# A change to a kernel

A Trainium2 kernel in raw Bass. Each change is traced through the code before it is run; then its result is given, and at the end why.

## The inputs

From the reference program:

~~~python
D_MODEL = 1024
BATCH = 1
SEQ = 512
DEPTH = 2
N_MIXERS = 4
HEAD_DIM = 64
N_HEADS = D_MODEL // HEAD_DIM
SWA_KV_HEADS = 4
SWA_WINDOW = 128
SWA_BLOCK = 128
NSA_KV_GROUPS = 2
NSA_CMP_LEN = 32
NSA_CMP_STRIDE = 16
NSA_SEL_LEN = 64
NSA_TOPK = 8
NSA_WINDOW = 512
NSA_QBLOCK = 64
NSA_FORCE_BONUS = 1.0e4
GLA_HEADS = 4
GLA_DK = D_MODEL // 2
GLA_DV = D_MODEL
GLA_GATE_RANK = 16
GLA_TAU = 16.0
GLA_CHUNK = 64
POOL_WINDOWS = (2, 4, 8, 16)
POOL_GROUP = D_MODEL // 4
MEM_LEN = 256
XATTN_HEADS = 4
FFN_DIM = 2816
DN_ALPHA = (2 * DEPTH) ** 0.25
DN_BETA = (8 * DEPTH) ** -0.25
LN_EPS = 1e-5
NEG_INF = -1e30
SWA_IN = N_HEADS * HEAD_DIM + 2 * SWA_KV_HEADS * HEAD_DIM
NSA_IN = N_HEADS * HEAD_DIM + 6 * NSA_KV_GROUPS * HEAD_DIM + 3 * N_HEADS
GLA_IN = 2 * GLA_DK + 2 * GLA_DV + GLA_GATE_RANK
kernel_name = 'hybrid_interleaved_deepnorm_macaron_block'
~~~

The reference program's inputs, by name, type and shape:

~~~text
x: float32 [1, 512, 1024]
mem: float32 [1, 256, 1024]
ln_g: float32 [2, 4, 1024]
ln_b: float32 [2, 4, 1024]
ffn1_w_gate: float32 [2, 1024, 2816]
ffn1_w_up: float32 [2, 1024, 2816]
ffn1_w_down: float32 [2, 2816, 1024]
ffn2_w_gate: float32 [2, 1024, 2816]
ffn2_w_up: float32 [2, 1024, 2816]
ffn2_w_down: float32 [2, 2816, 1024]
xattn_w_q: float32 [2, 1024, 1024]
xattn_w_kv: float32 [2, 1024, 2048]
xattn_w_o: float32 [2, 1024, 1024]
swa_w_in: float32 [1, 1024, 1536]
swa_sinks: float32 [1, 16]
swa_w_out: float32 [1, 1024, 1024]
nsa_w_in: float32 [1, 1024, 1840]
nsa_cmp_pos: float32 [1, 2, 32, 64]
nsa_cmp_w1: float32 [1, 2, 32, 64, 64]
nsa_cmp_w2: float32 [1, 2, 64, 64]
nsa_w_out: float32 [1, 1024, 1024]
gla_w_in: float32 [0, 1024, 3088]
gla_w_gate2: float32 [0, 16, 512]
gla_b_gate: float32 [0, 512]
gla_norm_g: float32 [0, 256]
gla_w_out: float32 [0, 1024, 1024]
pool_w: float32 [0, 4, 256, 256]
pool_scale: float32 [0, 1024]
~~~

## The kernel

This version passes the check below. Parts that the changes do not touch are left out, as marked.

~~~python
from contextlib import ExitStack
import numpy as np
import concourse.bass as bass
from concourse import mybir
ALU = mybir.AluOpType
ACT = mybir.ActivationFunctionType
AX = mybir.AxisListType
F32 = mybir.dt.float32
F32R = mybir.dt.float32r
I32 = mybir.dt.int32
P = 128
D = 1024
KC = D // P
SEQ = 512
NT = SEQ // P
# ... lines 16 to 20 left out
NPAIR = sum(FPARTS)
# ... lines 22 to 42 left out
S_BANK = (4, 5, 6)
# ... lines 44 to 47 left out
def head_pairs(kind):
    if kind == "swa":
# ... lines 50 to 55 left out
        self.kind, self.layer, self.ln = kind, layer, ln
# ... lines 57 to 61 left out
class Unit:
    def __init__(self, n, p, half, br, g, idx, i, width):
        self.n, self.p, self.half, self.br, self.g, self.idx, self.i, self.width = n, p, half, br, g, idx, i, width
class Turn:
    def __init__(self, m, p, br, g, parts, at, need):
        self.m, self.p, self.br, self.g, self.parts, self.at, self.need = m, p, br, g, parts, at, need
class Mixer:
    BEHIND = 2
    def __init__(self, kind):
        self.kind, self.pairs = kind, head_pairs(kind)
        lag = 6 if kind == "swa" else 7
        self.units, self.turns, self.values, self.base = [], [], [], []
        g = 0
        for p in range(8):
            self.base.append(len(self.units))
            first = len(self.values)
            for br in (("swa",) if kind == "swa" else ("sel", "cmp", "win")):
# ... lines 79 to 85 stand in the diff
                    i = NT - 1 - idx // 2
                    width = P * (i + 1 if br != "swa" else min(i + 1, 2))
                    self.units.append(Unit(n0 + idx, p, idx % 2, br, g, idx, i, width))
                for j in (3, 2, 1, 0):
                    need = n0 + 7 - 2 * j
                    whole = len(self.queries(j)) <= 2
                    for parts in ([[(0, j), (1, j)]] if whole else [[(0, j)], [(1, j)]]):
                        late = parts[0][0] if j == 0 and not whole else 0
                        self.turn(p, br, g, parts, need + lag + late, need)
                mine = [t for t in self.turns if t.g == g]
                for tiles in (((3, 2), (1, 0)) if br == "swa" else ((3, 2), (1,), (0,))):
                    self.values.append([t for t in mine if t.parts[0][1] in tiles])
                g += 1
            self.values[first:] = sorted(self.values[first:], key=lambda v: v[-1].at)
        self.base.append(len(self.units))
        self.turns.sort(key=lambda t: (t.at, t.m))
        for m, t in enumerate(self.turns):
            t.m = m
        self.n = len(self.units)
        self.end = max(t.at for t in self.turns) + self.BEHIND + 3
        self.after = [v[-1].at + self.BEHIND for v in self.values]
    def turn(self, p, br, g, parts, at, need):
        self.turns.append(Turn(len(self.turns), p, br, g, parts, at, need))
    def on_act(self, m):
        return self.kind == "nsa" and m % 2 == 0
    def copies(self, m):
        return sum(self.on_act(k) == self.on_act(m) for k in range(m + 1))
    def value_of(self, m):
        return [v for v, turns in enumerate(self.values) if any(t.m == m for t in turns)][0]
    def first_value(self, p):
        return min(v for v, turns in enumerate(self.values) if turns[0].p == p)
    def last_value(self, p):
        return max(v for v, turns in enumerate(self.values) if turns[0].p == p)
    def reciprocals(self, u):
        return sum(v.br == "cmp" or v.idx % 2 for v in self.units[:u.n + 1]) + (u.br != "cmp" and u.idx % 2 == 0)
# ... lines 121 to 127 stand in the diff
        out = []
# ... lines 129 to 141 stand in the diff
    return ["ks0", "ks1", "q0", "v0", "v1"] if kind == "swa" else ["kc", "vc", "ks", "kw", "q0", "vs", "vw", "gl"]
def plan():
    stages, sizes = [], []
    def slab(n=KC):
        sizes.append(n)
        return len(sizes) - 1
    fills = 0
    by_dve = [0]
    for ln in range(NLN):
        layer, which = divmod(ln, 4)
        kind = ("ffn", ("swa", "nsa")[layer % 2], "x", "ffn")[which]
# ... lines 153 to 174 left out
def build(nc, io):
    stages, sizes, by_dve = plan()
    total = len(sizes)
    with ExitStack() as ctx:
# ... lines 179 to 194 left out
        rf = sb("rf", [P, 4096])
        with nc.sbuf_tensor("pt", [P, 4, SEQ], F32R) as pt:
            pass
        pf = sb("pf", [P, 4, SEQ])
        f2 = sb("f2", [P, 4096])
        memv = mv[:].rearrange("p (s i d) -> p s i d", s=2, i=2)
        keys = mv[:].rearrange("p (s g k) -> p s g k", s=2, g=4)
        mem_hi = ra[:, 0:2048].rearrange("p (k m) -> p k m", k=KC)
        mem_lo = ra[:, 2048:4096].rearrange("p (k m) -> p k m", k=KC)
        kcmp = ra[:, 3840:3968].rearrange("p (s g n) -> p s g n", s=2, g=2)
        vcmp = rf[:, 3968:4096]
        gated = [f2[:, 512 * i:512 * (i + 1)] for i in range(2)]
        hidden = [f2[:, 1024 + 512 * i:1536 + 512 * i] for i in range(2)]
        dsum, qsum = f2[:, 0:512], f2[:, 512:1024]
        square = [f2[:, 1024 + 512 * i:1536 + 512 * i] for i in range(2)]
# ... lines 210 to 216 stand in the diff
        prob = [a[:, 1280 * i:1280 * (i + 1)] for a in (flat, rf) for i in range(3)]
        scmp = flat[:, 3840:4096]
        stack = [flat[:, 1280 + 1056 * n:1280 + 1056 * (n + 1)] for n in range(2)]
        probx = [flat[:, 1024 * i:1024 * (i + 1)].rearrange("p (i m) -> p i m", i=NT) for i in range(2)]
        lng = sb("lng", [P, NLN, KC])
# ... lines 222 to 224 left out
        ident = sb("ident", [P, P])
        sinks = sb("sinks", [P, HEADS])
        nsinks = sb("nsinks", [P, HEADS])
        dist = sb("dist", [P, 896])
        eps = sb("eps", [P, 1])
        gates = sb("gates", [P, NT, 48])
# ... lines 231 to 234 left out
        dist_i = f2[:, 0:896].bitcast(I32)
        negm, sums, rinv = (small[:, 32 * i:32 * (i + 1)] for i in range(3))
        m8, s8, r8, q8 = (small[:, 96 + 8 * i:104 + 8 * i] for i in range(4))
        msq4, var4, std4, rstd4 = (small[:, 128 + 4 * i:132 + 4 * i] for i in range(4))
        cst = small[:, 148:150]
        one = small[:, 150:151]
# ... lines 241 to 244 left out
        bank = [ctx.enter_context(nc.psum_tensor(f"bank{i}", [P, 512], F32)) for i in range(8)]
# ... lines 246 to 288 left out
        for st in stages:
            if st.kind == "ffn":
                names = ("gated", "hidden", "hhi", "hlo")
            elif st.kind == "x":
                names = ("qhi", "qlo", "s", "nm", "p", "rinv", "pn", "t", "hi", "lo", "pv", "ohi", "olo")
            else:
                names = ("khi", "klo", "vhi", "vlo", "qhi", "qlo", "s", "add", "p", "rinv", "pn", "t", "ta", "td",
                         "pv", "ohi", "olo", "chain")
                if st.kind == "nsa":
                    names += ("stk", "stk2", "c1", "bsb", "hsum", "gelu", "c2", "chi", "clo", "gexp", "gate",
                              "zero", "post")
            st.sem = {k: sem(f"{k}_{st.ln}") for k in names}
        mixers = {k: Mixer(k) for k in ("swa", "nsa")}
# ... lines 302 to 315 left out
        def out_reads(st, part, j):
            before = sum(KC * (len(s.out) - 1) + 1 for s in stages[:st.ln])
            return before + KC * part + j + 1
        def prob_at(M, u):
            if M.kind == "swa":
                return 257 * u.i - P * (u.i > 0) + 1
            return P * u.i * (u.i + 1) // 2
        def scores_at(M, u):
            return sS[u.half if M.kind == "swa" else u.n % 3]
        def prob_of(u):
            return prob[(2 * u.g + u.half) % 6]
        def x_load(engine, g):
            c = slice(X_PARTS[g], X_PARTS[g + 1])
# ... lines 329 to 346 left out
        def _(pool):
            at = [0]
            def feed(upto):
                while at[0] <= min(upto, total - 1):
                    s, n = at[0], sizes[at[0]]
                    at[0] += 1
# ... lines 353 to 357 left out
            pool.memset(ident[:], 0.0).then_inc(pool_set, 1)
# ... lines 359 to 362 left out
            pool.iota(dist_i[:, 0:512], [[1, 512]], base=-384, channel_multiplier=-1).then_inc(iota_done, 1)
            pool.iota(dist_i[:, 512:640].rearrange("p (i n) -> p i n", i=NT), [[-128, NT], [16, 32]], base=0,
                      channel_multiplier=-1).then_inc(iota_done, 1)
            pool.iota(dist_i[:, 640:896], [[1, 256]], base=-128, channel_multiplier=-1).then_inc(iota_done, 1)
            pool.wait_ge(pool_set, 5)
            pool.affine_select(out=ident[:], in_=ident[:], compare_op=ALU.not_equal, fill=1.0, base=0,
                               pattern=[[-1, P]], channel_multiplier=1).then_inc(pool_set, 1)
            def masks():
                pool.wait_ge(dist_f, 3)
                pool.affine_select(out=dist[:, 0:512], in_=dist[:, 0:512], compare_op=ALU.is_ge, fill=MASKED, base=384,
                                   pattern=[[-1, 512]], channel_multiplier=1).then_inc(dist_ready, 1)
                cd = dist[:, 512:640].rearrange("p (i n) -> p i n", i=NT)
                pool.affine_select(out=cd, in_=cd, compare_op=ALU.is_ge, fill=MASKED, base=-31,
                                   pattern=[[128, NT], [-16, 32]], channel_multiplier=1).then_inc(dist_ready, 1)
                pool.affine_select(out=dist[:, 640:896], in_=dist[:, 640:896], compare_op=ALU.is_ge, fill=MASKED,
                                   base=128, pattern=[[-1, 256]], channel_multiplier=1).then_inc(dist_ready, 1)
                pool.wait_ge(dist_ready, 3)
                pool.affine_select(out=dist[:, 640:896], in_=dist[:, 640:896], compare_op=ALU.is_ge, fill=MASKED,
                                   base=-1, pattern=[[1, 256]], channel_multiplier=-1).then_inc(dist_ready, 1)
                pool.wait_ge(consts_in, 64)
                pool.tensor_scalar(nsinks[:], sinks[:], -1.0, None, ALU.mult).then_inc(sinks_neg, 1)
            def base(st, j):
                pool.tensor_tensor(t[:, j, :], x_hi[:, j, :].bitcast(F32), x_lo[:, j, :].bitcast(F32),
                                   ALU.add).then_inc(base_in, 1)
            def ffn(st):
                for part in range(len(FPARTS)):
                    for n, (gate, up) in enumerate(st.up[part]):
# ... lines 390 to 394 left out
                        if part == 0 and st.ln - 1 not in KEEPS and st.ln and n >= 2 and n < 6:
                            if n == 2:
                                pool.wait_ge(x_ready, KC * (st.ln + 1))
                            base(st, 2 * (n - 2))
                            base(st, 2 * (n - 2) + 1)
                    for s in st.out[part]:
                        feed(s + 3)
            def out_bases(st, scratch, count, load=None):
# ... lines 403 to 405 left out
                for j in range(KC):
                    base(st, j)
# ... lines 408 to 414 left out
                pool.wait_ge(mem_hi_ready, n)
                pool.tensor_tensor(mem_lo, mem_raw, mem_hi.bitcast(F32), ALU.subtract).then_inc(mem_lo_ready, 1)
            def mixer(st):
                z, M = st.sem, mixers[st.kind]
                order = kv_order(st.kind)
                if st.kind == "nsa":
                    pool.wait_ge(slab_done, st.slab[order[0]])
                    pool.memset(kcmp.bitcast(F32), 0.0).then_inc(z["zero"], 1)
                    pool.memset(vcmp, 0.0).then_inc(z["zero"], 1)
# ... lines 424 to 430 stand in the diff
                feed(st.slab["q1"] + 1)
                for n in range(M.n + 1):
                    for p, k in M.q_chunks(n):
                        if k == 6:
                            feed(st.slab[f"q{p}"] + 3 if p < 7 else st.out[0][0] + 2)
                    if n == 0:
                        continue
# ... lines 438 to 446 stand in the diff
                    c = 8 * (u.g % 4) + u.idx
                    if st.kind == "swa":
                        pool.tensor_scalar(pr, pr, rinv[:, c:c + 1], one, ALU.mult, ALU.mult).then_inc(z["pn"], 1)
                    else:
                        col = 16 * (1 if u.br == "sel" else 2) + 2 * u.p + u.half
                        pool.tensor_scalar(pr, pr, rinv[:, c:c + 1], gates[:, u.i, col:col + 1], ALU.mult,
                                           ALU.mult).then_inc(z["pn"], 1)
                out_bases(st, z["t"], len(M.turns), 2 if st.kind == "swa" else 3)
            def cross(st):
                z = st.sem
                ahead = [st.slab["q6"], st.out[0][0], st.out[0][2], st.out[0][3]]
                for h in range(4):
                    feed(ahead[h])
                    for i in range(NT):
                        if i % 2 == 0:
                            pool.wait_ge(z["rinv"], 2 * h + i // 2 + 1)
                        c = 4 * (h % 4) + i
                        pool.tensor_scalar(probx[h % 2][:, i, :], probx[h % 2][:, i, :], rinv[:, c:c + 1], one,
                                           ALU.mult, ALU.mult).then_inc(z["pn"], 1)
# ... lines 466 to 494 left out
        def _(act):
            at = [0]
            def feed(upto):
                while at[0] <= min(upto, total - 1):
                    s, n = at[0], sizes[at[0]]
# ... lines 500 to 502 left out
                    act.activation(w_hi[:, slot(s), 0:n * P], w_raw[:, s % RAW, 0:n * P], ACT.Copy).then_inc(hi_ready, 1)
                    at[0] += 1
# ... lines 505 to 508 left out
            for k in range(KC):
                act.wait_ge(x_in[(0, 1, 2, 2, 3, 3, 4, 4)[k]], 16)
                act.activation(x_hi[:, k, :], t[:, k, :], ACT.Copy).then_inc(xhi_ready, 1)
# ... lines 512 to 520 left out
            def memory_round(n):
                act.wait_ge(mem_in, 16 * n)
                act.activation(mem_hi, mem_raw, ACT.Copy).then_inc(mem_hi_ready, 1)
            def ffn(st):
# ... lines 525 to 533 left out
                def hi(n, pair):
                    act.wait_ge(z["hidden"], pair + 1)
                    act.activation(h_hi[:, n, :], hidden[pair % 2], ACT.Copy).then_inc(z["hhi"], 1)
# ... lines 537 to 552 left out
            def square_chunk(st, j):
                n0 = KC * st.ln
                if j == 2:
                    act.activation(scratch1, eps[:, 0:1], ACT.Sqrt).then_inc(root_ready, 1)
                act.wait_ge(dev, n0 + j + 1)
# ... lines 558 to 560 left out
            def norm(st):
                n0 = KC * st.ln
                done = [0]
                def fill(upto):
                    while done[0] < min(upto, len(st.fill)):
# ... lines 566 to 568 left out
                        if c < KC:
                            act.activation(memk[:, 0, c:c + len(ss), :].rearrange("p c m -> p (c m)"),
                                           b[:, 0:MEM * len(ss)], ACT.Copy).then_inc(fill_hi, 1)
                        else:
                            f = P * (c - KC)
                            act.activation(memv[:, 0, :, f:f + 256], b[:].rearrange("p (i d) -> p i d", i=2),
                                           ACT.Copy).then_inc(fill_hi, 1)
# ... lines 576 to 584 left out
                if st is final:
                    act.wait_ge(cent, n0 + 1)
                    act.activation(mean_sb, bank[B_MEAN][:], ACT.Copy).then_inc(mean_here, 1)
                fill(1)
                ahead(0)
                for j in range(KC):
                    act.wait_ge(scaled, n0 + j + 1)
# ... lines 592 to 614 left out
            def turned(st, M, n):
                z = st.sem
                for tn in M.turns:
                    if tn.at == n and M.on_act(tn.m):
                        w = M.turn_width(tn)
                        act.wait_ge(z["t"], tn.m + 1)
                        if tn.m >= 4:
                            act.wait_ge(z["pv"], M.value_of(tn.m - 4) + 1)
                        act.activation(pf[:, tn.m % 4, 0:w], bank[T_BANK[tn.m % 2]][:, 0:w], ACT.Copy).then_inc(z["ta"], 1)
            def q_round(st, M, p, b):
                z = st.sem
                for half in range(2):
                    r = slice(64 * half, 64 * half + 64)
                    dst = (h_hi, h_lo)[half]
                    act.activation(dst[r, 6 + p % 2, :], b[r, :], ACT.Copy,
                                   scale=0.125 / slope(M.pairs[p][half])).then_inc(z["qhi"], 1)
            def keys_round(st, g, b):
                r = slice(64 * (g % 2), 64 * (g % 2) + 64)
                for copy in range(2):
                    act.activation(keys[64 * copy:64 * copy + 64, 0, g, :], b[r, :], ACT.Copy).then_inc(st.sem["khi"], 1)
            def mixer(st):
                z, M = st.sem, mixers[st.kind]
                sl = st.slab
                if st.kind == "swa":
                    feed(sl["v1"])
                    for c in range(2):
                        act.wait_ge(slab_done, sl[f"ks{c}"] + 1)
                        for half in range(2):
                            keys_round(st, 2 * c + half, bank[FIRST_BANK[c]])
# ... lines 644 to 647 left out
                    act.activation(vals[:, :, 0:2, :].rearrange("p b i d -> p i b d"),
                                   bank[5][:].rearrange("p (i b d) -> p i b d", i=2, b=2), ACT.Copy).then_inc(z["vhi"], 1)
                    feed(sl["q2"] + 1)
                else:
                    feed(sl["q0"] - 1)
                    for n, name in enumerate(("kc", "vc")):
                        act.wait_ge(slab_done, sl[name] + 1)
                        for g in range(2):
                            act.activation(stack[n][0:64, 512 * g:512 * g + 512],
                                           bank[FIRST_BANK[n]][64 * g:64 * g + 64, :], ACT.Copy).then_inc(z["stk2"], 1)
                    feed(sl["q0"])
                    for n, name in enumerate(("ks", "kw")):
                        act.wait_ge(slab_done, sl[name] + 1)
                        for half in range(2):
                            keys_round(st, 2 * n + half, bank[(4, 5)[n]])
                    feed(sl["vw"])
                    act.wait_ge(slab_done, sl["q0"] + 1)
                    q_round(st, M, 0, bank[6])
                    feed(sl["gl"])
                    for n in range(2):
                        act.wait_ge(z["c1"], n + 1)
                        act.activation(bsb[n][0:64, :], bank[(3, 5)[n]][64:128, 0:66], ACT.Copy).then_inc(z["bsb"], 1)
                    for n in range(2):
# ... lines 671 to 684 stand in the diff
                act.wait_ge(dist_ready, 4)
                for n in range(M.end):
                    for p, k in M.q_chunks(n):
                        if k == 4:
                            feed(sl[f"q{p}"] + 3 if p < 7 else st.out[0][0] + 2)
# ... lines 690 to 696 left out
                    for p in range(8):
                        v = M.last_value(p)
                        if M.after[v] + 1 == n:
                            act.wait_ge(z["pv"], v + 1)
                            act.activation(h_hi[:, p, :], bank[O_BANK[p % 2]][:], ACT.Copy).then_inc(z["ohi"], 1)
                memory_in()
                out_squares(st, 2 if st.kind == "swa" else 3)
            def values_nsa(st, i):
                z = st.sem
                src = bank[(7, 0, 1, 2)[i]]
                if i < NT - 1:
# ... lines 708 to 710 left out
                act.activation(vals[:, :, i, :], src[:, 0:256].rearrange("p (b d) -> p b d", b=2),
                               ACT.Copy).then_inc(z["vhi"], 1)
                act.activation(gates[:, i, :], src[:, 256:304], ACT.Exp, scale=-1.0).then_inc(z["gexp"], 1)
            def exponentials(st, M, u):
                z = st.sem
                act.wait_ge(z["add"], u.n + 1)
                if u.br == "cmp":
# ... lines 718 to 725 stand in the diff
                if u.g >= 3:
                    act.wait_ge(z["t"], max(tn.m for tn in M.turns if tn.g == u.g - 3) + 1)
                at0 = prob_at(M, u)
                c = 8 * (u.g % 4) + u.idx
                sink = int(st.kind == "swa")
                act.activation(prob_of(u)[:, at0 - sink:at0 + u.width], scores_at(M, u)[:, 0:u.width + sink], ACT.Exp,
                               bias=negm[:, c:c + 1], scale=-1.0, accum_out=sums[:, c:c + 1]).then_inc(z["p"], 1)
            def cross(st):
                z, sl = st.sem, st.slab
                def q_copy(c):
# ... lines 736 to 739 left out
                    act.activation(h_hi[:, 4 + 2 * (h % 2) + f, :], b[:], ACT.Copy, scale=1 / 16).then_inc(z["qhi"], 1)
                def turned(h, j):
                    act.wait_ge(z["t"], 2 * h + j + 1)
                    if h:
                        act.wait_ge(z["pv"], 2 * h)
                    act.activation(pt[:, j, :], bank[T_BANK[j]][:], ACT.Copy).then_inc(z["hi"], 1)
                for c in range(4):
                    q_copy(c)
                for h in range(4):
                    for i in range(NT):
# ... lines 750 to 766 left out
                    for f in range(2):
                        act.wait_ge(z["pv"], 2 * h + f + 1)
                        act.activation(h_hi[:, 2 * h + f, :], bank[O_BANK[f]][:], ACT.Copy).then_inc(z["ohi"], 1)
                out_squares(st)
            for st in stages:
# ... lines 772 to 778 left out
                if st.ln == 1:
                    act.dma_start(cpos[:], io["cmp_pos"]).then_inc(cmp_in, 16)
                    act.wait_ge(mem_lo_ready, 2)
                    act.dma_start(f2[:, 2048:4096], io["cmp_w1"]).then_inc(cmp_in, 16)
        @block.vector
        def _(dve):
            dve.wait_ge(iota_done, 3)
            dve.tensor_copy(dist[:, 0:512], dist_i[:, 0:512]).then_inc(dist_f, 1)
            dve.tensor_scalar(dist[:, 512:640], dist_i[:, 512:640], 15.5, None, ALU.add).then_inc(dist_f, 1)
            dve.tensor_copy(dist[:, 640:896], dist_i[:, 640:896]).then_inc(dist_f, 1)
# ... lines 789 to 798 left out
            def out_chunk(st, part, j):
                b = bank[OUT_BANK[j % 3]]
                n0 = KC * st.ln
                parts = len(st.out)
                last = part == parts - 1
# ... lines 804 to 808 left out
                if not last:
                    dve.wait_ge(slab_done, st.out[part][j] + 1)
                    if part == 0:
                        dve.scalar_tensor_tensor(out=tj, in0=tj, scalar=ALPHA, in1=b[:], op0=ALU.mult,
                                                 op1=ALU.add).then_inc(out_free, 1)
                    else:
                        dve.wait_ge(out_free, out_reads(st, part - 1, j))
                        dve.tensor_tensor(tj, tj, b[:], ALU.add).then_inc(out_free, 1)
# ... lines 817 to 819 left out
                if j == 0:
                    dve.wait_ge(slab_done, st.out[part][0] + 1)
                    if part == 0:
                        dve.scalar_tensor_tensor(out=tj, in0=tj, scalar=ALPHA, in1=b[:], op0=ALU.mult,
                                                 op1=ALU.add).then_inc(out_free, 1)
                    else:
                        dve.tensor_tensor(tj, tj, b[:], ALU.add).then_inc(out_free, 1)
# ... lines 827 to 838 left out
                dve.tensor_tensor(tj, tj, b[:], ALU.add).then_inc(dev, 1)
                dve.wait_ge(dev, n0 + j + 1)
                sofar = bank[B_MEAN][:]
                if j == 1:
                    dve.tensor_tensor(sofar, t[:, 0, :], tj, ALU.add).then_inc(dsum_ready, 1)
                else:
                    dve.wait_ge(dsum_ready, 7 * st.ln + j - 1)
                    dve.tensor_tensor(sofar if j < KC - 1 else dsum, sofar, tj, ALU.add).then_inc(dsum_ready, 1)
            def square_sum(st, j):
                dve.wait_ge(sq_ready, KC * st.ln + j + 1)
                sofar = bank[B_RSTD][:]
                if j == 1:
                    dve.tensor_tensor(sofar, square[0], square[1], ALU.add).then_inc(qsum_ready, 1)
                else:
                    dve.wait_ge(qsum_ready, 7 * st.ln + j - 1)
                    dve.tensor_tensor(sofar if j < KC - 1 else qsum, sofar, square[j % 2], ALU.add).then_inc(qsum_ready, 1)
            def norm(st):
                n0 = KC * st.ln
# ... lines 857 to 864 left out
                def scale(j):
                    if st is final and j in LAST:
                        dve.wait_ge(cent_pool, LAST.index(j) + 1)
                    else:
                        dve.wait_ge(cent, n0 + j + 1)
                    dve.scalar_tensor_tensor(out=t[:, j, :], in0=t[:, j, :], scalar=lng[:, st.ln, j:j + 1],
                                             in1=bank[B_RSTD][:], op0=ALU.mult, op1=ALU.mult).then_inc(scaled, 1)
                def lo(j):
                    dve.wait_ge(xhi_ready, KC * (st.ln + 1) + j + 1)
                    dve.wait_ge(scaled, n0 + j + 1)
# ... lines 875 to 913 left out
            def ffn(st):
                z = st.sem
                def hid(part, n, pair):
# ... lines 917 to 921 left out
                    dve.scalar_tensor_tensor(out=hidden[pair % 2], in0=gated[pair % 2], scalar=0.5,
                                             in1=bank[UP_BANK[(2 * pair + 1) % 4]][:], op0=ALU.mult,
                                             op1=ALU.mult).then_inc(z["hidden"], 1)
# ... lines 925 to 938 left out
            def q_rest(st, M, p, b):
                z = st.sem
                for half in range(2):
                    r, other = slice(64 * half, 64 * half + 64), slice(64 - 64 * half, 128 - 64 * half)
                    dst = (h_hi, h_lo)[half]
                    dve.wait_ge(z["qhi"], 2 * p + half + 1)
                    dve.scalar_tensor_tensor(out=dst[other, 6 + p % 2, :], in0=b[r, :],
                                             scalar=0.125 / slope(M.pairs[p][half]),
                                             in1=dst[r, 6 + p % 2, :].bitcast(F32), op0=ALU.mult,
                                             op1=ALU.subtract).then_inc(z["qlo"], 1)
            def keys_rest(st, g, b):
                r = slice(64 * (g % 2), 64 * (g % 2) + 64)
# ... lines 951 to 954 left out
            def mixer(st):
                z, M = st.sem, mixers[st.kind]
                chain = [0]
                def link(ins):
                    chain[0] += 1
                    ins.then_inc(z["chain"], 1)
                    dve.wait_ge(z["chain"], chain[0])
                if st.kind == "swa":
# ... lines 963 to 968 left out
                else:
# ... lines 970 to 974 left out
                    for g in range(4):
                        keys_rest(st, g, bank[(4, 5)[g // 2]])
                    q_rest(st, M, 0, bank[6])
                    for n in range(2):
                        b = bank[(3, 5)[n]]
                        dve.wait_ge(z["bsb"], n + 1)
                        link(dve.tensor_tensor(cst[0:64, n:n + 1], b[0:64, 64:65], bsb[n][0:64, 65:66], ALU.add))
                        if n == 0:
                            dve.wait_ge(z["zero"], 4)
                        hv = hsum[n][0:64, :].rearrange("p (g n) -> p g n", g=2)[:, :, 0:NCMP]
                        av = b[0:64, 0:64].rearrange("p (g n) -> p g n", g=2)[:, :, 0:NCMP]
                        bv = bsb[n][0:64, 0:64].rearrange("p (g n) -> p g n", g=2)[:, :, 1:32]
                        dve.scalar_tensor_tensor(out=hv, in0=av, scalar=cst[0:64, n:n + 1], in1=bv, op0=ALU.add,
                                                 op1=ALU.add).then_inc(z["hsum"], 1)
                    dve.wait_ge(z["chi"], 1)
                    dve.tensor_tensor(kcmp[:, 1, :, 0:NCMP],
                                      bank[4][:, 0:64].rearrange("p (g n) -> p g n", g=2)[:, :, 0:NCMP],
                                      kcmp[:, 0, :, 0:NCMP].bitcast(F32), ALU.subtract).then_inc(z["clo"], 1)
                    dve.wait_ge(z["gexp"], NT)
                    link(dve.tensor_scalar(gates[:], gates[:], 1.0, None, ALU.add))
                    dve.reciprocal(gates[:], gates[:]).then_inc(z["gate"], 1)
                    dve.wait_ge(z["gate"], 1)
                dve.wait_ge(dist_ready, 4)
                if st.kind == "swa":
                    dve.wait_ge(sinks_neg, 1)
# ... lines 1000 to 1015 stand in the diff
                        c = 8 * (u.g % 4) + u.idx - 1
                        dve.reciprocal(rinv[:, c:c + 2], sums[:, c:c + 2]).then_inc(z["rinv"], 1)
                def biased(u):
                    dve.wait_ge(z["s"], u.n + 1)
                    src = bank[S_BANK[u.n % 3]]
                    if u.br == "cmp":
# ... lines 1022 to 1030 stand in the diff
                        s3 = scmp.rearrange("p (c n) -> p c n", n=32)
                        dve.tensor_tensor(s3, s3, m8[:, :, None].to_broadcast([P, 8, 32]),
                                          ALU.subtract).then_inc(z["add"], 1)
                        return
                    ring = 2 if st.kind == "swa" else 3
                    if u.n >= ring:
                        dve.wait_ge(z["p"], u.n - ring + 1)
                    w = u.width
                    h = M.pairs[u.p][u.half]
                    c = 8 * (u.g % 4) + u.idx
                    if u.g >= 4 and u.idx == 0:
                        dve.wait_ge(z["pn"], max(v.n for v in M.units if v.g == u.g - 4) + 1)
                    dst = scores_at(M, u)
                    if st.kind == "swa":
                        bias, first = dist[:, 896 - w:896], nsinks[:, 2 * u.p + u.half:2 * u.p + u.half + 1]
                        if u.idx < 2:
                            link(dve.tensor_copy(dst[:, 0:1], first))
                        dst = dst[:, 1:w + 1]
                    else:
                        bias, first, dst = dist[:, 512 - w:512], 3.0e38, dst[:, 0:w]
                    dve.tensor_tensor_reduce(dst, src[:, 0:w], bias, -slope(h), first, ALU.add, ALU.min,
                                             negm[:, c:c + 1]).then_inc(z["add"], 1)
                for n in range(M.end):
# ... lines 1054 to 1057 left out
                    for tn in M.turns:
                        if tn.at == n and not M.on_act(tn.m):
                            w = M.turn_width(tn)
                            dve.wait_ge(z["t"], tn.m + 1)
                            if tn.m >= 4:
                                dve.wait_ge(z["pv"], M.value_of(tn.m - 4) + 1)
                            dve.tensor_copy(pf[:, tn.m % 4, 0:w], bank[T_BANK[tn.m % 2]][:, 0:w]).then_inc(z["td"], 1)
# ... lines 1065 to 1074 left out
            def cross(st):
                z = st.sem
                def q_rest_x(c):
                    h, f = divmod(c, 2)
                    b = bank[FIRST_BANK[c]] if c < 3 else bank[(7, 6)[c % 2]]
                    at = 4 + 2 * (h % 2) + f
                    dve.wait_ge(z["qhi"], c + 1)
                    dve.scalar_tensor_tensor(out=h_lo[:, at, :], in0=b[:], scalar=1 / 16, in1=h_hi[:, at, :].bitcast(F32),
                                             op0=ALU.mult, op1=ALU.subtract).then_inc(z["qlo"], 1)
                for c in range(4):
                    q_rest_x(c)
                for h in range(4):
                    for v in (2 * h, 2 * h + 1):
                        dve.wait_ge(z["s"], v + 1)
                        c = 2 * v
                        dve.tensor_reduce(negm[:, c:c + 2], bank[(5, 4)[v % 2]][:].rearrange("p (i m) -> p i m", i=2),
                                          AX.X, ALU.max, negate=True).then_inc(z["nm"], 1)
                    for v in (2 * h, 2 * h + 1):
                        dve.wait_ge(z["p"], 2 * v + 2)
                        dve.reciprocal(rinv[:, 2 * v:2 * v + 2], sums[:, 2 * v:2 * v + 2]).then_inc(z["rinv"], 1)
# ... lines 1095 to 1117 left out
        def _(pe):
            def chunk(s, dst, m_hi, m_lo, k, n, moving=SEQ):
                w = slice(k * P, (k + 1) * P)
# ... lines 1121 to 1236 left out
            def norm(st):
# ... lines 1238 to 1242 left out
                for i in range(NT):
# ... lines 1244 to 1247 left out
                for i in range(NT):
# ... lines 1249 to 1255 left out
                for i in range(NT):
                    last = pe.transpose(bank[B_RSTD][:, P * i:P * i + P], rstd4[:, i:i + 1].to_broadcast([P, P]), ident[:])
# ... lines 1258 to 1311 left out
            def scores(st, M, u):
                z = st.sem
                if u.n >= 3:
                    pe.wait_ge(z["add"], u.n - 2)
                elif u.n and st.kind == "swa":
                    pe.wait_ge(z[("vhi", "vlo")[u.n - 1]], 1)
                if u.n == M.base[u.p]:
                    pe.wait_ge(z["qlo"], 2 * u.p + 2)
                dst = bank[S_BANK[u.n % 3]]
                if u.br == "cmp":
# ... lines 1322 to 1330 stand in the diff
                g = {"swa": 2 * (u.p % 2), "sel": 0, "win": 2}[u.br] + u.half
                if u.p < 2 and u.idx < 2:
                    pe.wait_ge(z["klo"], 2 * g + 2)
                ks = slice(P * M.first_key(u.i), P * u.i + P)
                pe.matmul(dst[:, 0:u.width], q, keys[:, 0, g, ks], start=True, stop=False)
# ... lines 1336 to 1338 left out
            def turn(st, M, tn):
                z = st.sem
                pe.wait_ge(z["pn"], tn.need + 1)
                if tn.m >= 2:
                    copied(st, M, tn.m - 2)
                elif st.kind == "swa":
                    pe.wait_ge(z["klo"], 8)
                else:
# ... lines 1347 to 1354 stand in the diff
                for half, j in tn.parts:
                    for i in M.queries(j):
                        v = Unit(0, 0, half, tn.br, tn.g, 0, i, 0)
                        a = prob_at(M, v) + P * (j - M.first_key(i))
                        last = pe.transpose(dst[:, c:c + P], prob_of(v)[:, a:a + P], ident[:])
                        c += P
                last.then_inc(z["t"], 1)
            def values(st, M, v):
                z = st.sem
                turns = M.values[v]
                p = turns[0].p
                dst = bank[O_BANK[p % 2]]
# ... lines 1367 to 1374 stand in the diff
                    pe.wait_ge(z["olo"], p - 1)
                elif begin and p == 0 and st.kind == "swa":
                    pe.wait_ge(z["vhi"], 1)
# ... lines 1378 to 1384 stand in the diff
                    c = 0
                    for half, j in tn.parts:
                        w = P * len(M.queries(j))
                        parts.append((half, j, pf[:, tn.m % 4, c:c + w]))
                        c += w
                for n, (half, j, probs) in enumerate(parts):
                    rows, i0 = slice(64 * half, 64 * half + 64), M.queries(j)[0]
                    o = dst[rows, P * i0:P * (i0 + len(M.queries(j)))]
                    last = pe.matmul(o, vals[:, b, j, rows], probs, start=begin and n < 2, stop=end and n >= len(parts) - 2,
                                     skip_group_check=True)
                last.then_inc(z["pv"], 1)
            def mixer(st):
                z, M, sl = st.sem, mixers[st.kind], st.slab
                if st.kind == "swa":
# ... lines 1399 to 1401 left out
                    for i in range(NT):
# ... lines 1403 to 1405 left out
                else:
# ... lines 1407 to 1422 left out
                    for i in range(NT):
                        last = token_major([sl["vs"], sl["vw"], sl["gl"]], bank[(7, 0, 1, 2)[i]][:, 0:384], i, x_hi,
                                           x_lo, 384)
                        if i == NT - 1:
# ... lines 1427 to 1429 left out
                        if i == 0:
                            pe.wait_ge(z["gelu"], 1)
                            pe.matmul(bank[4][:, 0:64], cw2[0:64, 0:128], ch1[0][0:64, :], start=True,
                                      stop=True).then_inc(z["c2"], 1)
                            pe.wait_ge(z["gelu"], 2)
                            pe.wait_ge(z["qlo"], 2)
# ... lines 1436 to 1442 stand in the diff
                    for p, k in M.q_chunks(n):
                        q_chunk(st, M, p, k)
                    for tn in M.turns:
                        if tn.at == n:
                            turn(st, M, tn)
# ... lines 1448 to 1450 left out
                    if n == M.n:
                        pe.wait_ge(z["add"], M.n)
# ... lines 1453 to 1460 left out
            def cross(st):
# ... lines 1462 to 1468 left out
                def scores_x(h, v):
# ... lines 1470 to 1474 left out
                    for i in range(2):
                        r = slice(P * (2 * (v % 2) + i), P * (2 * (v % 2) + i) + P)
                        o = b[:, MEM * i:MEM * i + MEM]
                        for f in range(2):
                            at = 4 + 2 * (h % 2) + f
                            c = 2 * h + f
                            pe.matmul(o, h_hi[:, at, r], memk[:, 0, c, :], start=f == 0, stop=False)
                            pe.matmul(o, h_lo[:, at, r], memk[:, 0, c, :], start=False, stop=False)
                            last = pe.matmul(o, h_hi[:, at, r], memk[:, 1, c, :], start=False, stop=f == 1)
                    last.then_inc(z["s"], 1)
                def turn_x(h, j):
                    pe.wait_ge(z["pn"], 4 * h + 4)
# ... lines 1487 to 1490 left out
                    for i in range(NT):
                        last = pe.transpose(bank[T_BANK[j]][:, P * i:P * i + P], probx[h % 2][:, i, P * j:P * j + P],
                                            ident[:])
                    last.then_inc(z["t"], 1)
                def values_x(h, f):
# ... lines 1496 to 1498 left out
                    for j in range(2):
                        pe.wait_ge(z["lo"], 2 * h + j + 1)
                        w = slice(P * (2 * h + f), P * (2 * h + f) + P)
# ... lines 1502 to 1504 left out
                    last.then_inc(z["pv"], 1)
# ... lines 1506 to 1544 left out
def lay_out(a):
    w8, w7 = [], []
    mem_slabs = [slabs(w) for w in a["xattn_w_kv"]]
    def ffn(i, gate, up, down):
        g, u = slabs(a[gate][i]), slabs(a[up][i])
        at = 0
# ... lines 1551 to 1590 left out
    after = np.concatenate([pos[:, :, 1:], np.zeros_like(pos[:, :, :1])], 2)
# ... lines 1592 to 1614 left out
~~~

## The check

Each version is built for the chip and then run in the instruction-level simulator with its race detector on. The run must end, and the outputs must be finite and agree with the reference within bounds. A version can fail by a data race, a semaphore race, a deadlock, NaN or inf, wrong values, a read of memory that it has not written, or a refusal by the build. The simulator fills memory that was never written with NaN and refuses most reads of bytes that still belong to an earlier tile.

## Change 1, to the kernel above

~~~diff
--- before.py
+++ after.py
@@ -79,7 +79,7 @@
                 n0 = len(self.units)
                 if br == "cmp":
                     self.units.append(Unit(n0, p, None, br, None, 0, None, 256))
-                    self.turn(p, br, None, [(None, 0)], n0 + lag + 1, n0)
+                    self.turn(p, br, None, [(None, 0)], n0 + lag, n0)
                     self.values.append([self.turns[-1]])
                     continue
                 for idx in range(2 * NT):
@@ -121,7 +121,7 @@
     def queries(self, j):
         return list(range(j, min(j + 2, NT))) if self.kind == "swa" else list(range(j, NT))
     def turn_width(self, t):
-        return 512 if t.br == "cmp" else sum(P * len(self.queries(j)) for half, j in t.parts)
+        return 256 if t.br == "cmp" else sum(P * len(self.queries(j)) for half, j in t.parts)
     def first_key(self, i):
         return max(i - 1, 0) if self.kind == "swa" else 0
     def q_chunks(self, n):
@@ -129,13 +129,13 @@
         for p in range(7):
             b, length = self.base[p], self.base[p + 1] - self.base[p]
             for k in range(KC):
-                at = max(b + 0 + k * 6 // 8, 0) if self.kind == "swa" else b + 1 + (k if p == 0 else 3 * k // 2)
+                at = max(b - 1 + k * 5 // 8, 0) if self.kind == "swa" else b + 1 + k
                 if at == n:
                     out.append((p + 1, k))
         return out
     def q_done(self, n):
         for p in range(7):
-            if n == self.base[p] + (5 if self.kind == "swa" else 10 if p == 0 else 13):
+            if n == self.base[p] + (4 if self.kind == "swa" else 10):
                 return p + 1
         return None
 def kv_order(kind):
@@ -210,7 +210,7 @@
         mem_raw = f2[:, 2048:4096].rearrange("p (k m) -> p k m", k=KC)
         mean_sb = f2[:, 1024:1536]
         sS = [f2[:, 512 * i:512 * (i + 1)] for i in range(3)]
-        pcmp = f2[:, 1536:2048].rearrange("p (i n) -> p i n", i=NT)
+        pcmp = f2[:, 1536:1792]
         vals = f2[:, 2048:3072].rearrange("p (b i d) -> p b i d", b=2, i=NT)
         cw1 = f2[:, 2048:4096].rearrange("p (n l e) -> p n l e", n=2, l=8)
         flat = t[:].rearrange("p k s -> p (k s)")
@@ -424,7 +424,6 @@
                     for n in range(2):
                         pool.memset(hsum[n], 0.0).then_inc(z["zero"], 1)
                     pool.wait_ge(x_ready, KC * (st.ln + 1))
-                    pool.memset(pcmp, 0.0).then_inc(z["zero"], 1)
                     pool.wait_ge(cmp_in, 32)
                     for n in range(2):
                         pool.tensor_copy(stack[n][:, 1024:1056], cpos[:, 32 * n:32 * n + 32]).then_inc(z["stk"], 1)
@@ -438,9 +437,8 @@
                     u = M.units[n - 1]
                     pool.wait_ge(z["rinv"], M.reciprocals(u))
                     if u.br == "cmp":
-                        pc = pcmp[:, :, 0:64].rearrange("p i (h n) -> p i h n", h=2)
-                        r = r8.rearrange("p (i h) -> p i h", h=2)[:, :, :, None].to_broadcast([P, NT, 2, 32])
-                        pool.tensor_tensor(pc, pc, r, ALU.mult).then_inc(z["pn"], 1)
+                        pc = pcmp.rearrange("p (c n) -> p c n", n=32)
+                        pool.tensor_tensor(pc, pc, r8[:, :, None].to_broadcast([P, 8, 32]), ALU.mult).then_inc(z["pn"], 1)
                         continue
                     at0 = prob_at(M, u)
                     pr = prob_of(u)[:, at0:at0 + u.width]
@@ -671,14 +669,16 @@
                         act.wait_ge(z["hsum"], n + 1)
                         act.activation(ch1[n][0:64, :], hsum[n][0:64, :], ACT.Gelu_apprx_tanh).then_inc(z["gelu"], 1)
                     act.wait_ge(z["c2"], 1)
-                    act.wait_ge(z["zero"], 5)
+                    act.wait_ge(z["zero"], 4)
                     act.activation(kcmp[:, 0, :, 0:NCMP],
                                    bank[4][:, 0:64].rearrange("p (g n) -> p g n", g=2)[:, :, 0:NCMP],
                                    ACT.Copy).then_inc(z["chi"], 1)
                     act.wait_ge(z["c2"], 2)
-                    for g in range(2):
-                        r = slice(32 * g, 32 * g + 32)
-                        act.activation(vcmp[r, 64 * g:64 * g + 64], bank[6][r, 0:64], ACT.Copy).then_inc(z["chi"], 1)
+                    for b in range(2):
+                        for g in range(2):
+                            r = slice(32 * g, 32 * g + 32)
+                            act.activation(vcmp[64 * b + 32 * g:64 * b + 32 * g + 32, 64 * g:64 * g + 64], bank[6][r, 0:64],
+                                           ACT.Copy).then_inc(z["chi"], 1)
                     for i in range(NT):
                         values_nsa(st, i)
                     feed(sl["q2"] + 1)
@@ -718,8 +718,8 @@
                     if u.p:
                         act.wait_ge(z["t"], [tn.m for tn in M.turns if tn.br == "cmp" and tn.p == u.p - 1][0] + 1)
                     for half in range(2):
-                        ins = act.activation(pcmp[:, :, 32 * half:32 * half + 32],
-                                             scmp[:, P * half:P * half + P].rearrange("p (i n) -> p i n", i=NT),
+                        ins = act.activation(pcmp.rearrange("p (a b h n) -> p h b a n", a=2, b=2, h=2)[:, half],
+                                             scmp[:, P * half:P * half + P].rearrange("p (b a n) -> p b a n", a=2, b=2),
                                              ACT.Exp, scale=slope(M.pairs[u.p][half]))
                     ins.then_inc(z["p"], 1)
                     return
@@ -1000,16 +1000,15 @@
                 def recip(u):
                     if u.br == "cmp":
                         dve.wait_ge(z["p"], u.n + 1)
-                        pc = pcmp[:, :, 0:64].rearrange("p i (h n) -> p i h n", h=2)
-                        s = s8.rearrange("p (i h) -> p i h", h=2)
-                        link(dve.tensor_reduce(s, pc, AX.X, ALU.add))
+                        link(dve.tensor_reduce(s8, pcmp.rearrange("p (c n) -> p c n", n=32), AX.X, ALU.add))
                         link(dve.tensor_scalar(s8, s8, 1.0e-30, None, ALU.max))
                         link(dve.reciprocal(q8, s8))
                         if u.p:
                             dve.wait_ge(z["pn"], M.base[u.p - 1] + 9)
-                        dve.tensor_tensor(r8.rearrange("p (i h) -> p i h", h=2),
-                                          q8.rearrange("p (i h) -> p i h", h=2),
-                                          gates[:, :, 2 * u.p:2 * u.p + 2], ALU.mult).then_inc(z["rinv"], 1)
+                        dve.tensor_tensor(r8.rearrange("p (a b h) -> p a b h", a=2, b=2),
+                                          q8.rearrange("p (a b h) -> p a b h", a=2, b=2),
+                                          gates[:, :, 2 * u.p:2 * u.p + 2].rearrange("p (b a) h -> p a b h", a=2),
+                                          ALU.mult).then_inc(z["rinv"], 1)
                         return
                     if u.idx % 2:
                         dve.wait_ge(z["p"], u.n + 1)
@@ -1022,9 +1021,10 @@
                         if u.p:
                             dve.wait_ge(z["p"], M.base[u.p - 1] + 9)
                         sc = scmp.rearrange("p (h i n) -> p h i n", h=2, i=NT)
-                        dc = dist[:, 512:640][:, None, :].to_broadcast([P, 2, P])
-                        link(dve.tensor_tensor(scmp.rearrange("p (h c) -> p h c", h=2),
-                                               src[:, 0:256].rearrange("p (h c) -> p h c", h=2), dc, ALU.add))
+                        both = src.rearrange("p (h i s n) -> p s h i n", h=2, i=NT, s=2)
+                        dc = dist[:, 512:640].rearrange("p (i n) -> p i n", i=NT)[:, None].to_broadcast([P, 2, NT, 32])
+                        link(dve.tensor_tensor(sc, both[:, 0], dc, ALU.add))
+                        link(dve.tensor_tensor(sc, both[:, 1], sc, ALU.add))
                         m = m8.rearrange("p (h i) -> p h i", h=2)
                         link(dve.tensor_reduce(m, sc, AX.X, ALU.max))
                         link(dve.tensor_scalar(m8, m8, -1.0e29, None, ALU.max))
@@ -1322,9 +1322,8 @@
                     for half in range(2):
                         q = (h_hi, h_lo)[half][:, 6 + u.p % 2, :]
                         for i in range(NT):
-                            o = dst[:, P * half + 32 * i:P * half + 32 * i + 32]
-                            pe.matmul(o, q[:, P * i:P * i + P], kcmp[:, 0, half, :], start=True, stop=False)
-                            last = pe.matmul(o, q[:, P * i:P * i + P], kcmp[:, 1, half, :], start=False, stop=True)
+                            o = dst[:, 256 * half + 64 * i:256 * half + 64 * i + 64].rearrange("p (s n) -> p s n", s=2)
+                            last = pe.matmul(o, q[:, P * i:P * i + P], kcmp[:, :, half, :], start=True, stop=True)
                     last.then_inc(z["s"], 1)
                     return
                 q = (h_hi, h_lo)[u.half][:, 6 + u.p % 2, P * u.i:P * u.i + P]
@@ -1347,8 +1346,8 @@
                     pe.wait_ge(z["gexp"], NT)
                 dst = bank[T_BANK[tn.m % 2]]
                 if tn.br == "cmp":
-                    for i in range(NT):
-                        last = pe.transpose(dst[:, P * i:P * i + P], pcmp[:, i, :], ident[:])
+                    for a in range(2):
+                        last = pe.transpose(dst[:, P * a:P * a + P], pcmp[:, P * a:P * a + P], ident[:])
                     last.then_inc(z["t"], 1)
                     return
                 c = 0
@@ -1367,8 +1366,11 @@
                 for tn in turns:
                     copied(st, M, tn.m)
                 if turns[0].br == "cmp":
-                    pe.matmul(dst[:], vcmp, pf[:, turns[0].m % 4, :], start=False, stop=False,
-                              skip_group_check=True).then_inc(z["pv"], 1)
+                    for b in range(2):
+                        r = slice(64 * b, 64 * b + 64)
+                        last = pe.matmul(dst[:, 256 * b:256 * b + 256], vcmp[r, :], pf[r, turns[0].m % 4, 0:256], start=False,
+                                         stop=False, skip_group_check=True)
+                    last.then_inc(z["pv"], 1)
                     return
                 begin, end = v == M.first_value(p), v == M.last_value(p)
                 if begin and p >= 2:
@@ -1378,7 +1380,7 @@
                     pe.wait_ge(z["vlo"], 1)
                 elif begin and p == 0:
                     pe.wait_ge(z["vhi"], NT)
-                    pe.wait_ge(z["chi"], 3)
+                    pe.wait_ge(z["chi"], 5)
                 b = {"swa": p % 2, "sel": 0, "win": 1}[turns[0].br]
                 parts = []
                 for tn in turns:
@@ -1436,7 +1438,7 @@
                             pe.matmul(bank[6][0:64, 0:64], ch1[1][0:64, :], cw2[0:64, 128:192], start=True,
                                       stop=True).then_inc(z["c2"], 1)
                     pe.wait_ge(z["clo"], 1)
-                    pe.wait_ge(z["chi"], 3)
+                    pe.wait_ge(z["chi"], 5)
                 for n in range(M.end):
                     if n < M.n:
                         scores(st, M, M.units[n])
~~~

### Trace

1. Hunks in order.
- a. The cmp turn moves from `n0 + lag + 1` to `n0 + lag`.
- b. cmp `turn_width` goes from 512 to 256.
- c. `q_chunks`: swa `b-1+k*5//8`, nsa `b+1+k`. `q_done`: swa b+4, nsa b+10.
- d. `pcmp` becomes flat `f2[:, 1536:1792]`.
- e. Pool: `memset(pcmp)` and its `zero` increment are removed.
- f. Pool: the cmp normalise runs on `pcmp` as [8, 32].
- g. ACT: `zero` wait 5 to 4; four `vcmp` copies from bank 6 (`chi`).
- h. ACT: Exp writes `pcmp` as (a b h n).
- i. DVE `recip`: `s8`, `r8`, `gates` in (a b h) order.
- j. DVE `biased`: two adds from the 512-column score bank into `scmp`.
- k. PE cmp scores: one matmul per (half, i), 64 columns.
- l. PE cmp turn: two transposes.
- m. PE cmp values: two matmuls with K=64 into `bank[O_BANK[p % 2]]`.
- n, o. `chi` waits 3 to 5.

2. Counts (e, g, n, o). `zero` receives kcmp, vcmp and two hsum increments, 4 in total. ACT waits for 4 and DVE waits for 4, so both are met only by all four memsets. `chi` receives 1 (kcmp) + 4 = 5, which matches both PE waits. DVE's `wait_ge(z["chi"], 1)` still means the kcmp copy.
The removed block also followed `pool.wait_ge(x_ready, ...)`, which stays. Old `zero` 5 made ACT wait behind it. ACT's first `pcmp` write waits on `add`, which follows `s`, which follows PE's projections of x. Lines 1407 to 1422 hold the first of those projections and are left out.
Is any `pcmp` byte read unwritten? Exp writes 2 halves x 128 = 256 columns, the whole new view, before the reduce waits on `p`. No padding remains that needed the zeros.

3. Copies into `vcmp` (g). They read bank 6 partitions 0-31 or 32-63 and write partitions 0, 32, 64, 96, columns 64g to 64g+64. All starts are multiples of 32, and `keys_round` shows ACT moving 64 partitions between halves. The remaining bytes are the zeros covered by the `zero` wait. Rows 64b+32g+n hold group g, slot n. `values_nsa` follows on ACT with other operands.

4. Layout (h, i, f). `scmp` per half is (i n), with i = 2b + a under "(b a n)". The destination column is 128a + 64b + 32h + n, viewed as b a n, so the shapes agree at [2, 2, 32]. The reduce index is c = 4a + 2b + h. `gates[:, :, 2p:2p+2]` under "(b a) h -> a b h" gives i = 2b + a at (a, b, h). The pool multiply uses the same c. All three agree.

5. Scores (k, j). Half 0, i 0 writes columns 0-63; half 1, i 3 writes 448-511. One bank suffices. Each matmul has start and stop, so the cleared written-bits affect no later accumulation; the data stays readable. `kcmp[:, :, half, :]` is [s, 32], matching `o`. `both` decodes column 256h + 64i + 32s + n, as written. Each add has one PSUM input and three free dims. The second add reads `sc` after `link` on the first. The sum hi + lo + dist equals the old value up to rounding. The bank is released by `add` after both reads. Slot n = 31 is zero in kcmp and is masked by `dist` as before.

6. Turn (l, b, a). Transpose a puts (b, h, n) on partitions and token 128(2b+a)+q at column 128a+q. The copy moves 256 columns into `pf[:, m % 4, 0:256]`, all written.
Does the earlier `at` deadlock or tie? With base b, the cmp unit is n0 = b+8 and its turn is at b+15. Sel turns lie at b+14 (j=3, need b+1 gives b+8; j=2 b+10; j=1 b+12 twice; j=0 b+14 and b+15). The tie at b+15 sorts by creation, so sel comes first. The value groups tie on `at` too, and the stable sort keeps sel's last group first; `first_value` is the sel group of j = 3 and 2, which ends at b+10. The turn waits on `pn` n0+1, produced by Pool from DVE `rinv` of unit b+8; the lag of 7 equals that of the other turns. Lines 1054-1057 and 1448-1450 are left out.

7. Values, arithmetic (m). For b = 0, `vcmp[0:64]` transposed times `pf[0:64, 0:256]` gives tokens of i = 0, 1 in columns 0-255. For b = 1, rows 64-127 give i = 2, 3 in columns 256-511. Output rows 64h+d are correct. `start=False` adds onto the sel sums, whose first matmuls (j = 3, halves 0 and 1) cleared the bits, and j = 0 wrote all columns.

8. Values, bank (m). The Trainium skill, "TensorE: Matmul & The Clock Gate", states that the row tile comes from the partition where lhsT and rhs start, and that matmuls in distinct row groups run concurrently. Here b = 0 starts at partition 0 and b = 1 at partition 64, each with K = 64, so they are two row tiles. Both outputs have M = 128 (`vcmp[r, :]` has 128 columns), so both write all four quadrants of `bank[O_BANK[p % 2]]`, at disjoint columns.
The Trainium skill, "PSUM — Partial Sum Buffer", states that different row tiles cannot access one bank at once, that software must synchronise them, and that two TensorE writes from different row tiles of one tiling mode into one bank x quadrant raise the collision. Disjoint columns do not help.
Is there an ordering between them? The loop issues them back to back, with `then_inc(z["pv"], 1)` only on the last and no wait between. Start and end in program order does not prevent overlap. The sel and win matmuls use `vals[:, b, j, rows]` on all 128 partitions with different output quadrants, which are column tiles and allowed. `skip_group_check` concerns accumulation groups by its name; its implementation is not printed. This is an unordered PSUM bank conflict, first met at p = 0 of the nsa layer, on every pair.

9. q schedule (c). The q slot is `6 + p % 2`. For nsa, chunks of p+1 run at b+1 to b+8, `q_done` at b+10; these were the values for p = 0. Slot reuse: q of p+1 overwrites q of p-1, whose last scores are at b-1, and ACT's `exponentials` up to about b+8 waited on `add` beyond that.
For swa, p = 0 gives steps 0,0,0,0,1,2,2,3; p = 1 (b = 8) gives 7,7,8,8,9,10,10,11; done at b+4. The chunk at b-1 writes the projection bank after the previous round at b-4. The waits in `q_chunk` and lines 690-696 are left out, so that reuse cannot be judged. Pool's k = 6 at b+2 and ACT's k = 4 at b+1 still feed inside the loop ranges.

10. Weighing. Counts, layouts and values close. The swa rescheduling is an open possibility resting on unseen lines, and would appear as a race or a deadlock. The row-tile conflict of step 8 is certain from the printed lines, and nothing orders it. The forecast is a PSUM bank conflict reported as a data race; a builder refusal of the same pair is the second likeliest form.

Verdict before the run: it fails with a data race (chance of passing: 36 in 100).

### Result

The version failed with a data race.

~~~text
PsumBankConflict: PSUM bank conflict (core 0): PE WRITE(bank0) and the earlier PE WRITE(bank0) both use PSUM bank 0, partitions 0-31, and nothing orders them: the earlier instruction is PE instruction #7109 and engine PE is only synchronized with PE instructions through #7100. PSUM collision: two Tensor Engine matmuls from different row tiles (stationary operands at SBUF partitions 0 and 64, tiling mode 64x128) write the same PSUM bank quadrant (partitions 0-127 and 0-127) without ordering. The PE array runs different row tiles of one tiling mode concurrently; on trn2 this is NRT error 1004 (PSUM_COLLISION) at 4 or more fp32 columns per matmul and silently wrong sums at 1-2 columns.
Prior Instruction I-16715 :  PE Matmult wait:S[ta_5]>=4 out=[dt.float32@bank0_set:[[512, 128], [1, 256]]] in=[dt.float32@pf_set+1024:[[2048, 64], [1, 256]], dt.float32@rf_set+3968:[[4096, 64], [1, 128]]] start_tensor_calc=False stop_tensor_calc=False tile_size=(64, 128) tile_position=(0, 0) 
Current Instruction I-16716 :  PE Matmult out=[dt.float32@bank0_set+256:[[512, 128], [1, 256]]] in=[dt.float32@pf_set+132096:[[2048, 64], [1, 256]], dt.float32@rf_set+266112:[[4096, 64], [1, 128]]] start_tensor_calc=False stop_tensor_calc=False tile_size=(64, 128) tile_position=(64, 0)  update:S[pv_5]++1
~~~

## Trying a fix

Step 8 found this fault: I-16715 and I-16716 are its `b = 0` and `b = 1` matmuls for p = 0, at tile positions (0, 0) and (64, 0). Both write bank 0, columns 0-255 and 256-511. PE must wait for the first's completion before the second.

~~~diff
--- before.py
+++ after.py
@@ -297,5 +297,5 @@
                 if st.kind == "nsa":
                     names += ("stk", "stk2", "c1", "bsb", "hsum", "gelu", "c2", "chi", "clo", "gexp", "gate",
-                              "zero", "post")
+                              "zero", "post", "row")
             st.sem = {k: sem(f"{k}_{st.ln}") for k in names}
         mixers = {k: Mixer(k) for k in ("swa", "nsa")}
@@ -1371,4 +1371,7 @@
                         last = pe.matmul(dst[:, 256 * b:256 * b + 256], vcmp[r, :], pf[r, turns[0].m % 4, 0:256], start=False,
                                          stop=False, skip_group_check=True)
+                        if b == 0:
+                            last.then_inc(z["row"], 1)
+                            pe.wait_ge(z["row"], p + 1)
                     last.then_inc(z["pv"], 1)
                     return
~~~

The `b = 0` matmul raises `row` once per pair, and PE waits for p + 1 before `b = 1`, so the two row tiles cannot overlap. `pv` keeps one increment per value group. No other engine must act for the wait, so it adds no deadlock. One more semaphore is needed, which likely fits. The remaining risk is a later conflict in pairs 1 to 7 or a value error, since the failed run stopped at the first pair. Chance of passing: 83 in 100.

The patched version passed the check.

The pass confirms that a completion wait between the two matmuls closes the conflict; the patched version was not run on a chip. The patch cures the fault and keeps every part of the change. It gives up the overlap of the two row tiles and takes one more semaphore. "which likely fits" was a guess, since the left-out lines hold the rest of the semaphores; the build accepted it.

## Why change 1 failed

The deciding rule comes from the message and from the Trainium skill, "PSUM — Partial Sum Buffer": different row tiles may not access one bank at once, and software must order them. The kernel above was protected because its cmp value was one matmul with `vcmp` and `pf` on all 128 partitions, so there was a single row tile.

A chip would be harmed: at 256 columns per matmul, skill and message both give error 1004 (not run).

The trace in hindsight. Step 8 decided it, and the run with the added wait bears it out.

The clause of step 9 on ACT's `exponentials` does bear on the reuse of a q slot: the printed readers of a finished q slot are PE's score matmuls, which raise `s`, and the `add` that ACT waits on follows DVE's wait on `s`. The chunk and `q_done` figures of step 9 hold on recount: for b = 8 the first swa chunk of q(p+1) runs at step 7, and `q_done` puts the previous round at 0 + 4 = 4, which is b-4. In step 6, "Sel turns lie at b+14" names only one of the places of the six sel turns; the list in its parentheses, b+8 to b+15, is right.

Steps 2, 6 and 9 rested on left-out lines. The first run stopped in the nsa layer with no report from the swa schedule, and the patched version passed with both schedules unchanged. The builder refusal of step 10 did not occur.

To carry over. When two matmuls of one tiling mode use different row tiles, as when one full-partition matmul is split at partitions 0 and 64, check whether their outputs share a PSUM bank and quadrant; disjoint columns and program order do not separate row tiles. A wait on the first matmul's completion before the second orders them, and outputs in different banks do not meet at all.
